# A change to a kernel

A Trainium2 kernel in raw Bass for eight cores. Each change is traced through the code before it is run; then its result is given, and at the end why.

## The inputs

From the reference program:

~~~python
D_MODEL = 1024
BATCH = 8
SEQ = 2048
DEPTH = 1
DEC_BATCH = 128
DEC_SEQ = 8
PAST_LEN = 16384
PAGE_SIZE = 128
D_A = D_MODEL
D_B = D_MODEL
K_A = 3
K_B = 31
PLE_DIM = 256
EPS = 1e-6
LN_EPS = 1e-5
SPLITS = [D_A, 2 * D_A, 3 * D_A, 4 * D_A,
          4 * D_A + D_B, 4 * D_A + 2 * D_B, 4 * D_A + 3 * D_B,
          4 * D_A + 3 * D_B + D_MODEL]
D_IN = 4 * D_A + 3 * D_B + 2 * D_MODEL
kernel_name = "hybrid_shortconv_conformer_conv_decoder_step"
def setup_inputs(seed: int = 0) -> dict:
    key = jax.random.key(seed)
    ks = jax.random.split(key, 24)
    f32 = jnp.float32
    def nrm(k, shape, scale):
        return jax.random.normal(k, shape, f32) * scale
    return {
        "x_prompt": nrm(ks[0], (BATCH, SEQ, D_MODEL), 1.0),
        "x_sample": nrm(ks[1], (DEC_BATCH, DEC_SEQ, D_MODEL), 1.0),
        "state_conv_a": nrm(ks[2], (DEPTH, DEC_BATCH, K_A - 1, D_A), 1.0),
        "state_conv_b": nrm(ks[3], (DEPTH, DEC_BATCH, K_B - 1, D_B), 0.5),
        "p_prompt": nrm(ks[4], (DEPTH, BATCH, SEQ, PLE_DIM), 1.0),
        "p_sample": nrm(ks[5], (DEPTH, DEC_BATCH, DEC_SEQ, PLE_DIM), 1.0),
        "g_mix": 1.0 + nrm(ks[6], (DEPTH, D_MODEL), 0.02),
        "w_in": nrm(ks[7], (DEPTH, D_MODEL, D_IN), D_MODEL ** -0.5),
        "w_conv_a": nrm(ks[8], (DEPTH, K_A, D_A), K_A ** -0.5),
        "w_out_a": nrm(ks[9], (DEPTH, D_A, D_MODEL), D_A ** -0.5),
        "w_conv_b": nrm(ks[10], (DEPTH, K_B, D_B), K_B ** -0.5),
        "b_conv_b": nrm(ks[11], (DEPTH, D_B), 0.02),
        "ln_g": 1.0 + nrm(ks[12], (DEPTH, D_B), 0.02),
        "ln_b": nrm(ks[13], (DEPTH, D_B), 0.02),
        "w_out_b": nrm(ks[14], (DEPTH, D_B, D_MODEL), D_B ** -0.5),
        "w_o": nrm(ks[15], (DEPTH, D_MODEL, D_MODEL), D_MODEL ** -0.5),
        "w_pe": nrm(ks[16], (DEPTH, PLE_DIM, D_MODEL), PLE_DIM ** -0.5),
        "g_ple": 1.0 + nrm(ks[17], (DEPTH, D_MODEL), 0.02),
        "w_pg": nrm(ks[18], (DEPTH, D_MODEL, D_MODEL), D_MODEL ** -0.5),
        "g_final": 1.0 + nrm(ks[19], (D_MODEL,), 0.02),
    }
~~~

## The kernel

This version passes the check below. Parts that the changes do not touch are left out, as marked.

~~~python
import contextlib
import itertools
import numpy as np
import concourse.bass as bass
import concourse.mybir as mybir
from concourse.bass_utils import run_bass_kernel_spmd
F32 = mybir.dt.float32
BF16 = mybir.dt.bfloat16
AF = mybir.ActivationFunctionType
ALU = mybir.AluOpType
D = 1024
NCH = 8
KB = 31
EPS = 1e-6
LN_EPS = 1e-5
NTOK = 2176
V_GMIX, V_GPLE, V_BCONV, V_LNG, V_LNB = 0, 8, 16, 24, 32
V_WCA = 40
NV = 64
NPH = 8
NBL = 256
NQ = 8
NLAG = 5
NWIN = 336
CHUNKS = [(0, 512), (512, 512), (1024, 512), (1536, 512), (2048, 128)]
class Sched:
    def __init__(self, nc):
        self.nc = nc
        self.ops = []
        self.last_writer = {}
        self.readers = {}
        self.chan_count = {}
        self.inherit = {}
    def alias(self, new, old):
        got = set()
        for r in old:
            w = self.last_writer.get(r)
            if w is not None:
                got.add(w)
            got.update(self.readers.get(r, {}).values())
            got |= self.inherit.get(r, set())
        for r in new:
            self.inherit[r] = self.inherit.get(r, set()) | got
    def add(self, eng, fn, reads=(), writes=(), dma=None):
        idx = len(self.ops)
        chan = eng if dma is None else ("dma", dma)
        deps = set()
        raw = set()
        for r in reads:
            w = self.last_writer.get(r)
            if w is not None:
                deps.add(w)
                raw.add(w)
        for r in writes:
            deps |= self.inherit.pop(r, set())
            w = self.last_writer.get(r)
            if w is not None:
                deps.add(w)
            for rd in self.readers.get(r, {}).values():
                deps.add(rd)
        keep = set()
        for d in deps:
            o = self.ops[d]
            if o["chan"] == eng and dma is None:
                if eng == "pe":
                    continue
            keep.add(d)
        for r in reads:
            self.readers.setdefault(r, {})[chan] = idx
        for r in writes:
            self.last_writer[r] = idx
            self.readers[r] = {}
        seq = None
        if dma is not None:
            seq = self.chan_count.get(chan, 0) + 1
            self.chan_count[chan] = seq
        self.ops.append(dict(eng=eng, chan=chan, fn=fn, deps=keep, dma=dma, seq=seq,
                             signal=dma is not None))
        for d in keep:
            self.ops[d]["signal"] = True
        return idx
    def emit(self, final_wait_eng="sp"):
        nc = self.nc
        ops = self.ops
        cnt = {}
        for o in ops:
            if o["dma"] is None and o["signal"]:
                cnt[o["chan"]] = cnt.get(o["chan"], 0) + 1
                o["seq"] = cnt[o["chan"]]
        chans = []
        for o in ops:
            if o["signal"] and o["chan"] not in chans:
                chans.append(o["chan"])
        with contextlib.ExitStack() as st:
            sems = {}
            for c in chans:
                nm = "s_" + (c if isinstance(c, str) else "d_" + str(c[1]))
                sems[c] = st.enter_context(nc.semaphore(nm))
            block = st.enter_context(nc.Block())
            final = {}
            for o in ops:
                if o["dma"] is not None:
                    final[o["chan"]] = o["seq"] * 16
            def run(engname, e):
                waited = {}
                for o in ops:
                    if o["eng"] != engname:
                        continue
                    need = {}
                    for d in o["deps"]:
                        od = ops[d]
                        v = od["seq"] * (16 if od["dma"] is not None else 1)
                        if v > need.get(od["chan"], 0):
                            need[od["chan"]] = v
                    for c, v in need.items():
                        if waited.get(c, 0) >= v:
                            continue
                        e.wait_ge(sems[c], v)
                        waited[c] = v
                    ins = o["fn"](e)
                    if o["signal"]:
                        ins.then_inc(sems[o["chan"]], 16 if o["dma"] is not None else 1)
                if engname == final_wait_eng:
                    for c, v in final.items():
                        if waited.get(c, 0) < v:
                            e.wait_ge(sems[c], v)
            @block.tensor
            def _(e):
                run("pe", e)
            @block.scalar
            def _(e):
                run("act", e)
            @block.vector
            def _(e):
                run("dve", e)
            @block.gpsimd
            def _(e):
                run("pool", e)
            @block.sync
            def _(e):
                run("sp", e)
def build_program():
    nc = bass.Bass("TRN2", target_bir_lowering=False)
    def din(name, shape):
        return nc.dram_tensor(name, shape, F32, kind="ExternalInput").ap()
    def dout(name, shape):
        return nc.dram_tensor(name, shape, F32, kind="ExternalOutput").ap()
# ... lines 148 to 163 left out
    y_d = dout("y", [NTOK, D])
# ... lines 165 to 169 left out
    vd = [nc.dram_tensor(f"vd{j}", [128, 2048], BF16, kind="Internal").ap() for j in range(NCH)]
    vsd = [nc.dram_tensor(f"vsd{j}", [128, 128], BF16, kind="Internal").ap() for j in range(NCH)]
    csd = [nc.dram_tensor(f"csd{j}", [128, 128], F32, kind="Internal").ap() for j in range(NCH)]
    with contextlib.ExitStack() as st:
        BASE = 16512
        SIZE = 229344 - BASE
        st.enter_context(nc.sbuf_tensor("arena", [128, SIZE - 64], mybir.dt.uint8))
        size_of = {F32: 4, BF16: 2}
        def at(name, shape, dt, off):
            n = size_of[dt]
            for s in shape[1:]:
                n *= s
            assert off % 32 == 0 and off + n <= SIZE - 64, (name, off, n)
            return nc.alloc_sbuf_tensor_at("t_" + name, shape, dt, offset=BASE + off)
        cur = [0]
        def take(n):
            o = cur[0]
            cur[0] += (n + 31) // 32 * 32
            return o
        def sb(name, shape, dt):
            n = size_of[dt]
            for s in shape[1:]:
                n *= s
            return at(name, shape, dt, take(n))
# ... lines 194 to 202 left out
        mhalf = sb("mhalf", [128, 1], F32)
# ... lines 204 to 206 left out
        ssq = sb("ssq", [128, 64], F32)
        msq = sb("msq", [128, 64], F32)
        rsd = sb("rsd", [128, 64], F32)
# ... lines 210 to 218 left out
        NRING = 8
        o_ring = cur[0]
        ring = [sb(f"ring{i}", [128, NCH, 128], BF16) for i in range(NRING)]
        NTMP = 8
# ... lines 223 to 225 left out
        NVST = 4
# ... lines 227 to 229 left out
        NWP = 3
# ... lines 231 to 235 left out
        EARLY = ["tw"] + [f"vst{i}" for i in range(NVST)] + [f"v80{c}" for c in "zph"] + [f"v80p{q}" for q in range(NQ)]
        MID = EARLY + [f"v81{c}" for c in "zph"] + [f"v81p{q}" for q in range(NQ)] + [f"Wp{i}" for i in range(NWP)]
        LATE = MID + [f"c8{i}" for i in range(NC8)] + [f"c8s{i}" for i in range(2)] + [f"vs8{i}" for i in range(2)]
# ... lines 239 to 244 left out
        SX_RES = [f"sx{si}" for si in range(4)] + ["sxh", "sextsh", "sextsn", "bzh"]
# ... lines 246 to 248 left out
        YA_RES = [f"ya{j}_{si}" for j in range(NCH) for si in range(5)]
        cur[0] = max(cur[0], o_s2end)
        o_r4 = o_cb + 4 * NTOK * 4
        NXS = 6
        xs1 = [at(f"x1{i}", [128, D], F32, o_r4 + 4096 * i) for i in range(NXS)]
        NXB = 4
# ... lines 255 to 257 left out
        A = [at(f"A{i}", [128, D], F32, o) for i, o in enumerate((o_uT[2], o_uT[2] + 4096, o_ya, o_ya + 4096))]
# ... lines 259 to 262 left out
        wpe_t = at("wpe_t", [128, 2, D], BF16, o_X + 8192)
        B = [at(f"B{i}", [128, D], F32, o_ya + 4096 * (2 + i)) for i in range(2)]
        yt = [at(f"yt{i}", [128, D], F32, o_ya + 4096 * (4 + i)) for i in range(2)]
        gfin = at("gfin", [128, D], F32, o_ya + 4096 * 6)
        pT = [at(f"pT{i}", [128, 2, 128], BF16, o) for i, o in enumerate((o_hista, o_hista + 512, o_uT[3] + 6144))]
        ps = st.enter_context(nc.psum_tensor("ps", [128, 8, 512], F32))
        psb = ps.bitcast(BF16)
        S = Sched(nc)
        free_banks = list(range(8))
        def balloc():
            return free_banks.pop(0)
        def bfree(*bs):
            free_banks.extend(bs)
        def two(b0, b1, c0, c1, step=1):
            lo, hi = min(b0, b1), max(b0, b1)
            return ps[:, lo:hi + 1:hi - lo, c0:c1:step]
        def balloc2():
            age, lo = min((max(free_banks.index(b), free_banks.index(b + 1)), b) for b in free_banks if b + 1 in free_banks)
            free_banks.remove(lo)
            free_banks.remove(lo + 1)
            return lo, lo + 1
        tmp_ctr = [0]
        def talloc():
            k = tmp_ctr[0] % NTMP
            tmp_ctr[0] += 1
            return k
        SWQ = 6
        swq_ctr = [0]
        def swq():
            r = f"swq{swq_ctr[0] % SWQ}"
            swq_ctr[0] += 1
            return r
        def pdma(out, in_, reads, writes, key):
            S.add("pool", lambda e: e.dma_start(out=out, in_=in_), reads=reads, writes=list(writes) + [swq()], dma=key)
        def sdma(out, in_, reads, writes, key):
            S.add("sp", lambda e: e.dma_start(out=out, in_=in_), reads=reads, writes=writes, dma=key)
        WL, WG = [], []
        def add_group(srcs):
            WG.append(list(range(len(WL), len(WL) + len(srcs))))
            for sap in srcs:
                WL.append((sap, len(WG) - 1))
        def wcol(c0, j):
            return w_in[8 * c0 + j]
# ... lines 306 to 331 left out
        def pump(maxn=8):
            n = 0
            while n < maxn and ring_free and wnext[0] < len(WL):
                t = wnext[0]
                wnext[0] += 1
                n += 1
                k = ring_free.pop(0)
                slot_of[t] = k
                pdma(ring[k].rearrange("p k m -> p (k m)"), WL[t][0], [], [f"ring{k}"], f"ring{k}")
        def wgroup():
            g = gnext[0]
            gnext[0] += 1
            assert all(t in slot_of for t in WG[g]), "weight tile not prefetched"
            return g, [slot_of[t] for t in WG[g]]
        def wdone(g):
            for t in WG[g]:
                ring_free.append(slot_of[t])
            pump()
        def mm8(b, k_ring, rhs_fn, rhs_res_fn, n):
            for k in range(NCH):
                S.add("pe", lambda e, k=k: e.matmul(ps[:, b, 0:n], lhsT=ring[k_ring][:, k, :], rhs=rhs_fn(k),
                                                    start=(k == 0), stop=(k == NCH - 1)),
                      reads=[f"ring{k_ring}"] + rhs_res_fn(k), writes=[f"ps{b}"])
        def proj(b, k_ring, si, o=0, n=None):
            n = n or CHUNKS[si][1]
            tt = range(4 * si + o // 128, 4 * si + (o + n) // 128)
            res = [f"uT{t}" for t in tt], [f"uT{t}" for t in tt] + [f"uTh{t}" for t in tt]
            mm8(b, k_ring, lambda k: uT[si][:, k, o:o + n], lambda k: res[k // 4], n)
        stat_ctr = [0]
        def rms_stats(src_ap, src_res, junk_ap, junk_res):
            c = stat_ctr[0] % 64
            stat_ctr[0] += 1
            S.add("act", lambda e: e.activation(out=junk_ap, in_=src_ap, func=AF.Square, accum_out=ssq[:, c:c + 1]),
                  reads=src_res, writes=list(junk_res) + [f"ssq{c}"])
            S.add("pool", lambda e: e.tensor_scalar(out=msq[:, c:c + 1], in0=ssq[:, c:c + 1], scalar1=1.0 / D,
                                                    scalar2=EPS, op0=ALU.mult, op1=ALU.add),
                  reads=[f"ssq{c}"], writes=[f"msq{c}"])
            S.add("pool", lambda e: e.tensor_tensor(out=rsd[:, c:c + 1], in0=msq[:, c:c + 1], in1=mhalf[:, 0:1],
                                                    op=ALU.pow),
                  reads=[f"msq{c}", "mhalf"], writes=[f"rsd{c}"])
            return rsd[:, c:c + 1], f"rsd{c}"
        def vcol(off, j):
            return vecs[:, off + j:off + j + 1]
        TILES = [16] + list(range(16))
        xnext = [0]
        def s1_load(i, reads=()):
            assert i == xnext[0]
            xnext[0] += 1
            t = TILES[i]
            sdma(xs1[i % NXS][:], x_d[128 * t:128 * t + 128, :], reads, [f"x1{i % NXS}"], f"x1{i % NXS}")
# ... lines 382 to 389 left out
        def busy(n):
            b = balloc()
            for _ in range(n):
                S.add("pe", lambda e: e.matmul(ps[:, b, :], lhsT=xb1[3][:, 0:128], rhs=xb1[3][:, 0:512], start=True, stop=True),
                      reads=["xb13"], writes=[f"ps{b}"])
            bfree(b)
        busy(16)
        s1st = {}
        def parts(i):
            return [(0, 512), (512, 512)] if i < 3 else [(0, D)]
        def s1_a1(i):
            if i < len(TILES):
                xq, bq = i % NXS, i % NXB
                s1st[i] = rms_stats(xs1[xq][:], [f"x1{xq}"], xb1[bq][:], [f"xb1{bq}", f"xb1h{bq}"])
        def s1_a2(i):
            if i >= len(TILES):
                return
            xq, bq = i % NXS, i % NXB
            rs_ap, rs_res = s1st[i]
            for c, w in parts(i):
                S.add("act", lambda e, c=c, w=w: e.activation(out=xb1[bq][:, c:c + w], in_=xs1[xq][:, c:c + w], func=AF.Copy,
                                                              scale=rs_ap),
                      reads=[f"x1{xq}", rs_res], writes=[f"xb1{bq}" if c == 0 else f"xb1h{bq}"])
            while NXS <= xnext[0] <= i + NXS and xnext[0] < len(TILES):
                s1_load(xnext[0])
# ... lines 415 to 436 left out
        def vsd_store(j):
            pdma(vsd[j], vkeep_s[:, j, :], [f"vkeep_s{j}"], [f"vsd{j}"], f"vsd{j % 4}")
# ... lines 439 to 475 left out
        def hist_load(j):
            s = j % 2
            pdma(v8[s][:, :, 260:340], h8_d[j], [], [f"v8{s}h"], f"v8{s}h")
        def conv_load(j):
            s = j % 2
            if j >= 2:
                hist_load(j)
            if j < 7:
                sdma(v8[s][:, :, 4:260], vd[j].rearrange("c (a m) -> (c a) m", m=NBL).rearrange("(q r) m -> r q m", r=128),
                     [f"vd{j}_{si}" for si in range(4)], [f"v8{s}p"], f"v8{s}p")
            else:
                for q in range(NQ):
                    sdma(v8[s][:, q, 4:260], vrow[16 * q:16 * q + 16, :].rearrange("c (a m) -> c a m", m=NBL),
                         [f"vst{i}" for i in range(NVST)], [f"v8{s}p"] if q == 0 else [f"v8{s}p{q}"], f"v8{s}p{q}")
        def vs_load(j):
            s = j % 2
            sdma(vs8[s][:], vsd[j].rearrange("c (a m) -> (c a) m", m=16).rearrange("(q r) m -> r q m", r=128),
                 [f"vsd{j}"], [f"vs8{s}"], f"vs8{s}")
        def conv_samples(j):
            s = j % 2
            S.add("dve", lambda e: e.tensor_copy(out=v8[s][:, :, 264:340:5], in_=vs8[s][:]),
                  reads=[f"vs8{s}"], writes=[f"v8{s}h"])
            if j + 2 < NCH:
                vs_pend.append(j + 2)
        def w_build(j, hh):
            w = (2 * j + hh) % NWP
            c0 = (j * NQ + 4 * hh) * NLAG
            S.add("dve", lambda e: e.tensor_tensor(
                out=Wp[w].rearrange("p a (c b) -> p a c b", b=NPH),
                in0=mask.rearrange("p (c b) -> p c b", b=NPH).unsqueeze(1).to_broadcast([128, 4 * NLAG, 16, NPH]),
                in1=tw[:, c0:c0 + 4 * NLAG, :].unsqueeze(2).to_broadcast([128, 4 * NLAG, 16, NPH]), op=ALU.mult),
                reads=["tw", "mask"], writes=[f"Wp{w}"])
# ... lines 508 to 537 left out
        def w_next(k):
            if NWP <= k < 2 * NCH:
                w_build(k // 2, k % 2)
        def conv_back(j):
            sdma(cb[:, j, 2048:NTOK], csd[j], [f"csd{j}"], [f"c{j}_4"], f"cbs{j % 2}")
        def crow(j, si):
            return [f"c{j}_4"] if si == 4 else [f"cq{j}_{q}" for q in range(NQ)]
        def acc_s(j):
            for a, b, sis in ((0, 1024, (0, 1)), (1024, NTOK, (2, 3, 4))):
                if j == 0:
                    S.add("dve", lambda e, a=a, b=b: e.tensor_scalar(
                        out=accs[:, a:b], in0=cb[:, j, a:b], scalar1=vcol(V_BCONV, j), scalar2=None, op0=ALU.add),
                        reads=sum((crow(j, si) for si in sis), ["vecs"]), writes=[f"accs{si}" for si in sis])
                else:
                    S.add("dve", lambda e, a=a, b=b: e.scalar_tensor_tensor(
                        out=accs[:, a:b], in0=cb[:, j, a:b], scalar=vcol(V_BCONV, j), in1=accs[:, a:b],
                        op0=ALU.add, op1=ALU.add),
                        reads=sum((crow(j, si) for si in sis), ["vecs"]) + [f"accs{si}" for si in sis],
                        writes=[f"accs{si}" for si in sis])
# ... lines 557 to 570 left out
        def acc(j):
            acc_s(j)
            acc_q(j)
# ... lines 574 to 625 left out
        def s3_job(j, si):
# ... lines 627 to 646 left out
            if si == 3:
                S.add("pool", lambda e: e.tensor_copy(out=sx[:, 0:2, 1:NBL], in_=sx[:, 8:10, 0:NBL - 1]),
                      reads=["sx3"], writes=["sxh"])
                S.add("pool", lambda e: e.tensor_copy(out=skeep[:, j, :].unsqueeze(2), in_=sx[:, 8:10, NBL - 1:NBL]),
                      reads=["sx3"], writes=[f"skeep{j}"])
            if si == 4:
                S.add("pool", lambda e: e.tensor_copy(out=skeep_s[:, j, :], in_=sexts[:, 128:160]),
                      reads=["sextsn"], writes=[f"skeep_s{j}"])
            tz = talloc()
            S.add("act", lambda e: e.activation(out=tmp[tz][:, 0:n], in_=ps[:, bz, 0:n], func=AF.Silu),
                  reads=[f"ps{bz}"], writes=[f"tmp{tz}"])
            if si == 3:
                zap, zres = bzh[:, 0:n], "bzh"
            else:
                zap, zres = tmp[tz][:, 0:n], f"tmp{tz}"
            S.add("dve", lambda e: e.tensor_tensor(out=zap, in0=ps[:, bb, 0:n], in1=tmp[tz][:, 0:n], op=ALU.mult),
                  reads=[f"ps{bb}", f"tmp{tz}"], writes=[zres])
            bfree(bh, bc, bz, bb)
            if si != 3:
                taps(j, si, zap, zres)
# ... lines 667 to 669 left out
        def s4_pre(j, si):
            off, n = CHUNKS[si]
            tx = talloc()
            S.add("dve", lambda e: e.scalar_tensor_tensor(
                out=tmp[tx][:, 0:n], in0=cb[:, j, off:off + n], scalar=vcol(V_BCONV, j), in1=accq[:, off:off + n],
                op0=ALU.add, op1=ALU.mult),
                reads=crow(j, si) + [f"cr{j}_{si}", f"accq{si}", "vecs"], writes=[f"tmp{tx}"])
            S.add("dve", lambda e: e.tensor_tensor(
# ... lines 678 to 683 left out
        def s4_job(j, si):
            off, n = CHUNKS[si]
            if j not in s4w:
                s4w[j] = wgroup()
            g, (kz,) = s4w[j]
            pz = balloc()
            proj(pz, kz, si)
            if si == 4:
                wdone(g)
            tx, tb = s4x[j, si], talloc()
            S.add("act", lambda e: e.activation(out=tmp[tb][:, 0:n], in_=ps[:, pz, 0:n], func=AF.Silu),
                  reads=[f"ps{pz}"], writes=[f"tmp{tb}"])
            S.add("dve", lambda e: e.tensor_tensor(
                out=cbb[:, j, 2 * off:2 * off + n], in0=tmp[tx][:, 0:n], in1=tmp[tb][:, 0:n], op=ALU.mult),
                reads=[f"tmp{tx}", f"tmp{tb}"], writes=[f"yb{j}_{si}", f"cr{j}_{si}"])
            bfree(pz)
        s5w = {}
        def s5_job(j, si):
            off, n = CHUNKS[si]
            if j not in s5w:
                s5w[j] = wgroup()
            g, (kga, kgb, ka, kbb) = s5w[j]
            pga, pgb, pya, pyb = [balloc() for _ in range(4)]
            proj(pga, kga, si)
            proj(pgb, kgb, si)
            mm8(pya, ka, lambda k: yaT[:, k, off:off + n], lambda k: [f"ya{k}_{si}"], n)
            mm8(pyb, kbb, lambda k: cbb[:, k, 2 * off:2 * off + n], lambda k: [f"yb{k}_{si}"], n)
            if si == 4:
                wdone(g)
            ta, tb = talloc(), talloc()
            for p, t in ((pga, ta), (pgb, tb)):
                S.add("act", lambda e, p=p, t=t: e.activation(out=tmp[t][:, 0:n], in_=ps[:, p, 0:n], func=AF.Sigmoid),
                      reads=[f"ps{p}"], writes=[f"tmp{t}"])
            for p, t in ((pya, ta), (pyb, tb)):
                S.add("dve", lambda e, p=p, t=t: e.tensor_tensor(out=tmp[t][:, 0:n], in0=ps[:, p, 0:n],
                                                                 in1=tmp[t][:, 0:n], op=ALU.mult),
                      reads=[f"ps{p}", f"tmp{t}"], writes=[f"tmp{t}"])
            S.add("dve", lambda e: e.tensor_tensor(
                out=cbb[:, j, 2 * off + n:2 * off + 2 * n], in0=tmp[ta][:, 0:n], in1=tmp[tb][:, 0:n], op=ALU.add),
                reads=[f"tmp{ta}", f"tmp{tb}", f"cr{j}_{si}"], writes=[f"m{j}_{si}"])
            bfree(pga, pgb, pya, pyb)
        s6 = {}
        def s6_x(t):
            q = t % 3
            sdma(xs[q][:], x_d[128 * t:128 * t + 128, :], [], [f"xs{q}"], f"xs{q}")
        def s6_p(t):
            pdma(pT[t % 3][:], pT_d[:, :, 128 * t:128 * t + 128], [], [f"pT{t % 3}"], f"pT{t % 3}")
        def s6_A(t):
            si = 4 if t == 16 else t // 4
            o, n = CHUNKS[si]
            mcol = 2 * o + n + 128 * t - o
            q, x, w = t % 3, t % 2, t % 4
            b0, b1 = balloc2()
            for h, b in enumerate((b0, b1)):
                for k in range(NCH):
                    S.add("pe", lambda e, h=h, b=b, k=k: e.matmul(
                        ps[:, b, :], lhsT=cbb[:, k, mcol:mcol + 128], rhs=wo_t[:, k, 512 * h:512 * h + 512],
                        start=(k == 0), stop=(k == NCH - 1)),
                        reads=[f"m{k}_{si}", f"wo{k // 4}"], writes=[f"ps{b}"])
            S.add("dve", lambda e: e.tensor_tensor(
                out=A[w].rearrange("p (h d) -> p h d", h=2), in0=two(b0, b1, 0, 512),
                in1=xs[q].rearrange("p (h d) -> p h d", h=2), op=ALU.add),
                reads=[f"ps{b0}", f"ps{b1}", f"xs{q}"], writes=[f"A{w}"])
            bfree(b0, b1)
            S.add("dve", lambda e: e.tensor_tensor(out=xb[x][:], in0=A[w][:], in1=gple[:], op=ALU.mult),
                  reads=[f"A{w}", "gple"], writes=[f"xb{x}"])
            S.add("sp", lambda e: e.dma_start_transpose(out=u2T[q][:], in_=xb[x][:]),
                  reads=[f"xb{x}"], writes=[f"u2T{q}"], dma=f"u2T{q}")
            s6[t] = rms_stats(A[w][:], [f"A{w}"], xs[q][:], [f"xs{q}"])
        def s6_Cpe(t):
            x = t % 2
            g0, g1 = balloc2()
            e0, e1 = balloc2()
            for h, b in enumerate((g0, g1)):
                for k in range(NCH):
                    S.add("pe", lambda e, h=h, b=b, k=k: e.matmul(
                        ps[:, b, :], lhsT=u2T[t % 3][:, k, :], rhs=wpg_t[:, k, 512 * h:512 * h + 512],
                        start=(k == 0), stop=(k == NCH - 1)),
                        reads=[f"u2T{t % 3}", f"wpg{k // 4}"], writes=[f"ps{b}"])
            for h, b in enumerate((e0, e1)):
                for k in range(2):
                    S.add("pe", lambda e, h=h, b=b, k=k: e.matmul(
                        ps[:, b, :], lhsT=pT[t % 3][:, k, :], rhs=wpe_t[:, k, 512 * h:512 * h + 512],
                        start=(k == 0), stop=(k == 1)),
                        reads=[f"pT{t % 3}", "wpe"], writes=[f"ps{b}"])
            rs_ap, rs_res = s6[t]
            S.add("act", lambda e: e.activation(out=B[x].rearrange("p (h d) -> p h d", h=2), in_=two(g0, g1, 0, 512),
                                                func=AF.Sigmoid, scale=rs_ap),
                  reads=[f"ps{g0}", f"ps{g1}", rs_res], writes=[f"B{x}"])
            bfree(g0, g1)
            return e0, e1
        def s6_Cend(t, eb):
            e0, e1 = eb
            x, w = t % 2, t % 4
            bv = B[x].rearrange("p (h d) -> p h d", h=2)
            S.add("dve", lambda e: e.tensor_tensor(out=bv, in0=two(e0, e1, 0, 512), in1=bv, op=ALU.mult),
                  reads=[f"ps{e0}", f"ps{e1}", f"B{x}"], writes=[f"B{x}"])
            bfree(e0, e1)
            S.add("dve", lambda e: e.tensor_tensor(out=B[x][:], in0=B[x][:], in1=A[w][:], op=ALU.add),
                  reads=[f"B{x}", f"A{w}"], writes=[f"B{x}"])
        def s6_sum(t):
            x = t % 2
            s6["y", t] = rms_stats(B[x][:], [f"B{x}"], yt[x][:], [f"yt{x}"])
        def s6_out(t):
            x = t % 2
            rs_ap, rs_res = s6["y", t]
            S.add("dve", lambda e: e.scalar_tensor_tensor(out=yt[x][:], in0=B[x][:], scalar=rs_ap, in1=gfin[:],
                                                          op0=ALU.mult, op1=ALU.mult),
                  reads=[f"B{x}", rs_res, "gfin"], writes=[f"yt{x}"])
            sdma(y_d[128 * t:128 * t + 128, :], yt[x][:], [f"yt{x}"], [], f"yt{x}")
        def s6_last(t):
            x, w = t % 2, t % 4
            parts = [(0, 512), (512, 256), (768, 256)]
            ebs = balloc2()
            rs_ap, rs_res = s6[t]
            for h, b in enumerate(ebs):
                for k in range(2):
                    S.add("pe", lambda e, h=h, b=b, k=k: e.matmul(
                        ps[:, b, :], lhsT=pT[t % 3][:, k, :], rhs=wpe_t[:, k, 512 * h:512 * h + 512],
                        start=(k == 0), stop=(k == 1)),
                        reads=[f"pT{t % 3}", "wpe"], writes=[f"ps{b}"])
            gbs = [balloc() for _ in parts]
            for (o, n), b in zip(parts, gbs):
                for k in range(NCH):
                    S.add("pe", lambda e, o=o, n=n, b=b, k=k: e.matmul(
                        ps[:, b, 0:n], lhsT=u2T[t % 3][:, k, :], rhs=wpg_t[:, k, o:o + n],
                        start=(k == 0), stop=(k == NCH - 1)),
                        reads=[f"u2T{t % 3}", f"wpg{k // 4}"], writes=[f"ps{b}"])
            c = stat_ctr[0] % 64
            stat_ctr[0] += len(parts)
            def sig(i):
                (o, n), b = parts[i], gbs[i]
                S.add("act", lambda e: e.activation(out=B[x][:, o:o + n], in_=ps[:, b, 0:n], func=AF.Sigmoid, scale=rs_ap),
                      reads=[f"ps{b}", rs_res], writes=[f"B{x}h{i}"])
            def comb(i):
                (o, n), b = parts[i], ebs[parts[i][0] // 512]
                S.add("dve", lambda e: e.tensor_tensor(out=B[x][:, o:o + n], in0=ps[:, b, o % 512:o % 512 + n],
                                                       in1=B[x][:, o:o + n], op=ALU.mult),
                      reads=[f"ps{b}", f"B{x}h{i}"], writes=[f"B{x}h{i}"])
                S.add("dve", lambda e: e.tensor_tensor(out=B[x][:, o:o + n], in0=B[x][:, o:o + n], in1=A[w][:, o:o + n],
                                                       op=ALU.add),
                      reads=[f"B{x}h{i}", f"A{w}"], writes=[f"B{x}h{i}"])
            def sqr(i):
                o, n = parts[i]
                S.add("act", lambda e: e.activation(out=yt[x][:, o:o + n], in_=B[x][:, o:o + n], func=AF.Square,
                                                    accum_out=ssq[:, c + i:c + i + 1]),
                      reads=[f"B{x}h{i}"], writes=[f"yt{x}h{i}", f"ssq{c + i}"])
                S.add("pool", lambda e: e.tensor_scalar(
                    out=msq[:, c + i:c + i + 1], in0=ssq[:, c + i:c + i + 1], scalar1=1.0 / D,
                    scalar2=EPS if i == 0 else msq[:, c + i - 1:c + i], op0=ALU.mult, op1=ALU.add),
                    reads=[f"ssq{c + i}"] + ([f"msq{c + i - 1}"] if i else []), writes=[f"msq{c + i}"])
            sig(0)
            s6_sum(t - 1)
            comb(0)
            sig(1)
            sig(2)
            sqr(0)
            comb(1)
            comb(2)
            sqr(1)
            sqr(2)
            s6_out(t - 1)
            cl = c + len(parts) - 1
            S.add("pool", lambda e: e.tensor_tensor(out=rsd[:, c:c + 1], in0=msq[:, cl:cl + 1], in1=mhalf[:, 0:1],
                                                    op=ALU.pow),
                  reads=[f"msq{cl}", "mhalf"], writes=[f"rsd{c}"])
            for h in range(2):
                hs = slice(512 * h, 512 * h + 512)
                rr = [f"B{x}h0"] if h == 0 else [f"B{x}h1", f"B{x}h2"]
                yr = [f"yt{x}h0"] if h == 0 else [f"yt{x}h1", f"yt{x}h2"]
                S.add("dve", lambda e, hs=hs: e.scalar_tensor_tensor(
                    out=yt[x][:, hs], in0=B[x][:, hs], scalar=rsd[:, c:c + 1], in1=gfin[:, hs], op0=ALU.mult, op1=ALU.mult),
                    reads=rr + [f"rsd{c}", "gfin"], writes=yr)
                sdma(y_d[128 * t:128 * t + 128, hs], yt[x][:, hs], yr, [], f"yl{h}")
            bfree(*gbs, *ebs)
        s1_a1(0)
        s1_load(2, ["ssq0"])
        pump(2)
        s1_a2(0)
        s1_b(0)
        busy(10)
        nxt = [7]
        def s1_step():
            i = nxt[0]
            if i < len(TILES):
                nxt[0] += 1
                s1_b(i)
                s1_a2(i + 1)
                s1_a1(i + 2)
        def s1_load5():
            s1_load(5, ["ssq2"])
        def piece(j, i):
            if i == 0:
                s2_proj(j, 4)
            else:
                s2_proj(j, 0, 128 * (i - 1), 128)
        s1_a1(1)
        s1_load(3, ["ssq1"])
        s1_load(4, ["rsd1"])
        pump(2)
        s1_a2(1)
        FIRST = [(0, 0), (s1_b, 1), (busy, 4), (s1_a1, 2), (s1_load5, None), (0, 1), (s1_a2, 2), (1, 0), (1, 1), (s1_b, 2),
                 (busy, 4), (s1_a1, 3), (0, 2), (s1_a2, 3), (1, 2), (2, 0), (s1_b, 3), (s1_a1, 4), (2, 1), (s1_a2, 4),
                 (2, 2), (0, 3), (s1_b, 4), (s1_a1, 5), (1, 3), (s1_a2, 5), (2, 3), (0, 4), (s1_b, 5), (s1_a1, 6), (1, 4),
                 (s1_a2, 6), (2, 4), (3, 0), (s1_b, 6), (s1_a1, 7), (3, 1), (s1_a2, 7), (3, 2), (s1_a1, 8), (3, 3), (3, 4)]
        for f, i in FIRST:
            if f in (0, 1, 2, 3):
                piece(f, i)
            elif i is None:
                f()
            else:
                f(i)
        PIECES = []
        PIECES += [(1, 0, 256, (1, 0, 1, 0)), (1, 256, 256, (1, 1, 1, 0)), (2, 0, 256, (1, 1, 0, 1)),
                   (2, 256, 256, (1, 0, 1, 0)), (3, 0, 512, (0, 0, 0, 0))]
        builds = [(0, 0), (0, 1), (1, 0)]
        for p, (si, o, n, prep) in enumerate(PIECES):
            for j in range(4):
                if si == 3 and 1 <= j < 3:
# ... lines 903 to 913 left out
            if p == 0:
                S.add("pool", lambda e: e.memset(onesf, 1.0), writes=["onesf"])
                S.add("pool", lambda e: e.memset(epsc[:], LN_EPS), writes=["epsc"])
                for i in range(2):
                    S.add("pool", lambda e, i=i: e.memset(v8[i][:, :, 0:4], 0.0), writes=[f"v8{i}z"])
                for j in range(4):
                    vsd_store(j)
                pdma(mask[:], mask_d, [], ["mask"], "mask")
                pdma(tw.rearrange("p a b -> p (a b)"), tw_d, [], ["tw"], "tw")
                sdma(hista[:], sa_d, [], ["hista"], "hista")
        S.alias([f"cq{q}_{g}" for q in range(4, 8) for g in range(NQ)] + [f"c{q}_4" for q in range(4, 8)], X1_RES)
        jobs = [(j, si) for j in range(4, 8) for si in (4, 0, 1, 2, 3)]
        halves = [(j, h) for j in range(NCH) for h in range(2)]
        POS = [2, 3, 4, 5, 6, 7, 8, 9, 11, 13, 16, 18]
# ... lines 928 to 930 left out
        def half():
            k = hk[0]
            j, h = halves[k]
            hk[0] += 1
            conv_half(j, h)
            if h == 0 and j >= 1:
                conv_back(j - 1)
            if h == 1 and j + 2 < NCH:
                pend.append(j + 2)
        def half_end(k):
            w_next(k + NWP)
            j, h = halves[k]
            if h == 1 and j >= 2:
                acc_s(j - 2)
            if h == 0 and j >= 3:
                acc_q(j - 3)
        owed = []
        for i, (j, si) in enumerate(jobs):
            for c in range(6):
                if POS[2 * c] - (c > 0) == i:
# ... lines 951 to 961 left out
            while pend and (pend[0] < j or (pend[0] == j and si == 3)):
                conv_load(pend.pop(0))
            if i == len(jobs) - 3:
                conv_samples(6)
        while owed:
            half_end(owed.pop(0))
        for _ in range(2):
            half()
            half_end(hk[0] - 1)
        S.alias(SX_RES, EARLY)
        S.add("pool", lambda e: e.memset(sx[:, 0:2, 0:1], 0.0), writes=["sxh"])
        conv_samples(7)
        s3_job(0, 3)
        for _ in range(2):
            half()
            half_end(hk[0] - 1)
        S.alias([f"ya{j}_{si}" for j in range(5) for si in range(5)], MID)
        S.alias([f"ya{j}_{si}" for j in range(5, 8) for si in range(5)], LATE)
        s3_job(0, 0)
        conv_back(7)
# ... lines 982 to 994 left out
        s3_job(1, 4)
        sdma(ncbp_d, vkeep.rearrange("p a b -> p (a b)"), [f"vkeep{j}" for j in range(NCH)], [], "o_ncbp")
        sdma(ncbs_new_d, vkeep_s.rearrange("p a b -> p (a b)"), [f"vkeep_s{j}" for j in range(NCH)], ["vkdone"], "o_ncbs")
        todo = weave[10:]
        for i, (kind, j, si) in enumerate(todo):
            if kind == "a":
                for nx in itertools.takewhile(lambda w: w[0] == "b", todo[i + 1:]):
                    s4_pre(*nx[1:])
                s3_job(j, si)
            else:
                s4_job(j, si)
        sdma(ncap_d, skeep.rearrange("p a b -> p (a b)"), [f"skeep{j}" for j in range(NCH)], [], "o_ncap")
        sdma(ncas_d, skeep_s.rearrange("p a b -> p (a b)"), [f"skeep_s{j}" for j in range(NCH)], [], "o_ncas")
        sdma(ncbs_hist_d, sbh_d, [], [], "o_hist")
        ACC = [f"acc{c}{si}" for c in "sq" for si in range(5)]
        S.alias(["wo0", "wo1"], ACC)
        S.alias(["wpe", "xs0", "xs1"], SX_RES)
        S.alias(["pT0", "pT1"], ["hista"])
        for j in range(NCH - 1):
            for si in range(5):
# ... lines 1015 to 1017 left out
            if j == 2:
                pdma(wpe_t[:], w_pe, [], ["wpe"], "wpe")
            if j == 5:
                s6_x(0)
                s6_x(1)
                s6_p(0)
                s6_p(1)
        j = NCH - 1
        s5_job(j, 0)
        s5_job(j, 1)
        S.alias(["wpg0", "wpg1"], [f"uT{t}" for t in range(8)])
        for h in range(2):
            pdma(wpg_t[:, 4 * h:4 * h + 4, :], w_pg[:, 4 * h:4 * h + 4, :], [], [f"wpg{h}"], f"wpg{h}")
        assert {0, 1, 3, 4} <= set(ring_free)
        S.alias(["gple"], ["ring0", "ring1"])
        S.alias(["xb0"], ["ring3"])
        S.alias(["xb1"], ["ring4"])
        S.alias(["u2T0", "u2T1"], ["vkdone"] + [f"vkeep_s{i}" for i in range(NCH)])
        sdma(gple[:], gple_d, [], ["gple"], "gple")
        s5_job(j, 2)
        S.alias(["A0", "A1"], [f"uT{t}" for t in range(8, 12)])
        s6_A(0)
        s5_job(j, 3)
        S.alias(["u2T2", "xs2", "pT2"], [f"uT{t}" for t in range(12, 16)])
        s6_x(2)
        s6_p(2)
        s6_A(1)
        s5_job(j, 4)
        S.alias(["A2", "A3", "B0", "B1", "yt0", "yt1", "gfin"], YA_RES)
        sdma(gfin[:], gfin_d, [], ["gfin"], "gfin")
        s6_x(3)
        s6_A(2)
        s6_x(4)
        NT = NTOK // 128
        for t in range(NT - 1):
            eb = s6_Cpe(t)
            if t + 3 < NT:
                s6_p(t + 3)
            s6_Cend(t, eb)
            if t < NT - 2:
                s6_sum(t)
            if t + 5 < NT:
                s6_x(t + 5)
            if t + 3 < NT:
                s6_A(t + 3)
            if t < NT - 2:
                s6_out(t)
        x = (NT - 1) % 2
        S.alias([f"B{x}h{i}" for i in range(3)], [f"B{x}"])
        S.alias([f"yt{x}h{i}" for i in range(3)], [f"yt{x}"])
        s6_last(NT - 1)
        S.emit()
    return nc
_CACHE = {}
def kernel(x_prompt, x_sample, state_conv_a, state_conv_b, p_prompt, p_sample,
           g_mix, w_in, w_conv_a, w_out_a, w_conv_b, b_conv_b, ln_g, ln_b,
           w_out_b, w_o, w_pe, g_ple, w_pg, g_final):
    f = lambda a: np.ascontiguousarray(np.asarray(a, dtype=np.float32))
    NC = 8
    def fm(v):
        return f(v).reshape(8, 128).T
    vecs = np.zeros((128, NV), np.float32)
    vecs[:, V_GMIX:V_GMIX + 8] = fm(g_mix[0])
    vecs[:, V_GPLE:V_GPLE + 8] = fm(g_ple[0])
    vecs[:, V_BCONV:V_BCONV + 8] = fm(b_conv_b[0])
    vecs[:, V_LNG:V_LNG + 8] = fm(ln_g[0])
    vecs[:, V_LNB:V_LNB + 8] = fm(ln_b[0])
    vecs[:, V_WCA:V_WCA + 24] = f(w_conv_a[0]).reshape(3, 8, 128).transpose(2, 1, 0).reshape(128, 24)
    bylag = np.zeros((D, 7 + 40), np.float32)
    bylag[:, 7:7 + KB] = f(w_conv_b[0])[::-1].T
    tw = np.zeros((NCH * NQ, 16, NPH, NLAG * NPH), np.float32)
    for a in range(NPH):
        tw[:, :, a, :] = bylag[:, 7 - a:47 - a].reshape(NCH * NQ, 16, NLAG * NPH)
    tw = f(tw.reshape(NCH * NQ, 128, NLAG * NPH).transpose(1, 0, 2).reshape(128, -1))
    mask = f(np.repeat(np.repeat(np.eye(16, dtype=np.float32), NPH, axis=0), NPH, axis=1))
    gple = np.ascontiguousarray(np.broadcast_to(f(g_ple[0])[None, :], (128, D)))
    gfin = np.ascontiguousarray(np.broadcast_to(f(g_final)[None, :], (128, D)))
    vecs = f(np.concatenate([vecs, np.eye(128, dtype=np.float32)], axis=1))
    def cols(w):
        n = w.shape[1] // 128
        return f(f(w).reshape(8, 128, n, 128).transpose(2, 1, 0, 3).reshape(n, 128, D))
    def rows(w):
        return f(f(w).reshape(-1, 128, D).transpose(1, 0, 2))
    shared = dict(w_in=cols(w_in[0]), w_oa=cols(w_out_a[0]), w_ob=cols(w_out_b[0]), w_o=rows(w_o[0]),
                  w_pg=rows(w_pg[0]), w_pe=rows(w_pe[0]), tw=tw, mask=mask, vecs=vecs, gfin=gfin, gple=gple)
    def phases(a):
        return f(a).reshape(NBL, NPH, -1).transpose(1, 0, 2).reshape(NPH * NBL, -1)
# ... lines 1105 to 1108 left out
    for c in range(NC):
# ... lines 1110 to 1114 left out
        p = np.concatenate([phases(p_prompt[c]), ps_], axis=0)
        m["pT"] = f(p.reshape(NTOK, 2, 128).transpose(2, 1, 0))
        m["sa"] = f(sa[s0:s0 + 16].transpose(2, 1, 0).reshape(8, 128, 32).transpose(1, 0, 2))
        hist = np.zeros((16, 40, D), np.float32)
# ... lines 1119 to 1122 left out
        in_maps.append(m)
    if "nc" not in _CACHE:
        _CACHE["nc"] = build_program()
    res = run_bass_kernel_spmd(_CACHE["nc"], in_maps, core_ids=list(range(NC)))
    R = res.results
    def unphase(y):
        return y.reshape(NPH, NBL, D).transpose(1, 0, 2).reshape(NPH * NBL, D)
# ... lines 1130 to 1144 left out
~~~

## The check

Each version is built for the chip and then run in the instruction-level simulator with its race detector on. The run must end, and the outputs must be finite and agree with the reference within bounds. A version can fail by a data race, a semaphore race, a deadlock, NaN or inf, wrong values, a read of memory that it has not written, or a refusal by the build. The simulator fills memory that was never written with NaN and refuses most reads of bytes that still belong to an earlier tile.

## Change 1, to the kernel above

~~~diff
--- before.py
+++ after.py
@@ -791,71 +791,98 @@
                                                           op0=ALU.mult, op1=ALU.mult),
                   reads=[f"B{x}", rs_res, "gfin"], writes=[f"yt{x}"])
             sdma(y_d[128 * t:128 * t + 128, :], yt[x][:], [f"yt{x}"], [], f"yt{x}")
-        def s6_last(t):
-            x, w = t % 2, t % 4
-            parts = [(0, 512), (512, 256), (768, 256)]
-            ebs = balloc2()
-            rs_ap, rs_res = s6[t]
-            for h, b in enumerate(ebs):
-                for k in range(2):
-                    S.add("pe", lambda e, h=h, b=b, k=k: e.matmul(
-                        ps[:, b, :], lhsT=pT[t % 3][:, k, :], rhs=wpe_t[:, k, 512 * h:512 * h + 512],
-                        start=(k == 0), stop=(k == 1)),
-                        reads=[f"pT{t % 3}", "wpe"], writes=[f"ps{b}"])
-            gbs = [balloc() for _ in parts]
-            for (o, n), b in zip(parts, gbs):
+        def s6_tail(t):
+            ta, tb = t - 1, t
+            parts = {ta: [(0, 512), (512, 512)], tb: [(0, 512), (512, 256), (768, 256)]}
+            gb, eb, cc = {}, {}, {}
+            def gates(t, i):
+                o, n = parts[t][i]
+                b = gb[t, i] = balloc()
                 for k in range(NCH):
-                    S.add("pe", lambda e, o=o, n=n, b=b, k=k: e.matmul(
+                    S.add("pe", lambda e, k=k: e.matmul(
                         ps[:, b, 0:n], lhsT=u2T[t % 3][:, k, :], rhs=wpg_t[:, k, o:o + n],
                         start=(k == 0), stop=(k == NCH - 1)),
                         reads=[f"u2T{t % 3}", f"wpg{k // 4}"], writes=[f"ps{b}"])
-            c = stat_ctr[0] % 64
-            stat_ctr[0] += len(parts)
-            def sig(i):
-                (o, n), b = parts[i], gbs[i]
+            def emb(t):
+                for h in range(2):
+                    b = eb[t, h] = balloc()
+                    for k in range(2):
+                        S.add("pe", lambda e, h=h, b=b, k=k: e.matmul(
+                            ps[:, b, :], lhsT=pT[t % 3][:, k, :], rhs=wpe_t[:, k, 512 * h:512 * h + 512],
+                            start=(k == 0), stop=(k == 1)),
+                            reads=[f"pT{t % 3}", "wpe"], writes=[f"ps{b}"])
+            def sig(t, i):
+                (o, n), b, x = parts[t][i], gb[t, i], t % 2
+                rs_ap, rs_res = s6[t]
                 S.add("act", lambda e: e.activation(out=B[x][:, o:o + n], in_=ps[:, b, 0:n], func=AF.Sigmoid, scale=rs_ap),
                       reads=[f"ps{b}", rs_res], writes=[f"B{x}h{i}"])
-            def comb(i):
-                (o, n), b = parts[i], ebs[parts[i][0] // 512]
+            def comb(t, i):
+                (o, n), b, x, w = parts[t][i], eb[t, parts[t][i][0] // 512], t % 2, t % 4
                 S.add("dve", lambda e: e.tensor_tensor(out=B[x][:, o:o + n], in0=ps[:, b, o % 512:o % 512 + n],
                                                        in1=B[x][:, o:o + n], op=ALU.mult),
                       reads=[f"ps{b}", f"B{x}h{i}"], writes=[f"B{x}h{i}"])
                 S.add("dve", lambda e: e.tensor_tensor(out=B[x][:, o:o + n], in0=B[x][:, o:o + n], in1=A[w][:, o:o + n],
                                                        op=ALU.add),
                       reads=[f"B{x}h{i}", f"A{w}"], writes=[f"B{x}h{i}"])
-            def sqr(i):
-                o, n = parts[i]
+            def sqr(t, i):
+                (o, n), x = parts[t][i], t % 2
+                if t not in cc:
+                    cc[t] = stat_ctr[0] % 64
+                    stat_ctr[0] += 3
+                c, last = cc[t] + i, i == len(parts[t]) - 1
                 S.add("act", lambda e: e.activation(out=yt[x][:, o:o + n], in_=B[x][:, o:o + n], func=AF.Square,
-                                                    accum_out=ssq[:, c + i:c + i + 1]),
-                      reads=[f"B{x}h{i}"], writes=[f"yt{x}h{i}", f"ssq{c + i}"])
+                                                    accum_out=ssq[:, c:c + 1]),
+                      reads=[f"B{x}h{i}"], writes=[f"yt{x}h{i}", f"ssq{c}"])
                 S.add("pool", lambda e: e.tensor_scalar(
-                    out=msq[:, c + i:c + i + 1], in0=ssq[:, c + i:c + i + 1], scalar1=1.0 / D,
-                    scalar2=EPS if i == 0 else msq[:, c + i - 1:c + i], op0=ALU.mult, op1=ALU.add),
-                    reads=[f"ssq{c + i}"] + ([f"msq{c + i - 1}"] if i else []), writes=[f"msq{c + i}"])
-            sig(0)
-            s6_sum(t - 1)
-            comb(0)
-            sig(1)
-            sig(2)
-            sqr(0)
-            comb(1)
-            comb(2)
-            sqr(1)
-            sqr(2)
-            s6_out(t - 1)
-            cl = c + len(parts) - 1
-            S.add("pool", lambda e: e.tensor_tensor(out=rsd[:, c:c + 1], in0=msq[:, cl:cl + 1], in1=mhalf[:, 0:1],
-                                                    op=ALU.pow),
-                  reads=[f"msq{cl}", "mhalf"], writes=[f"rsd{c}"])
-            for h in range(2):
-                hs = slice(512 * h, 512 * h + 512)
-                rr = [f"B{x}h0"] if h == 0 else [f"B{x}h1", f"B{x}h2"]
-                yr = [f"yt{x}h0"] if h == 0 else [f"yt{x}h1", f"yt{x}h2"]
-                S.add("dve", lambda e, hs=hs: e.scalar_tensor_tensor(
-                    out=yt[x][:, hs], in0=B[x][:, hs], scalar=rsd[:, c:c + 1], in1=gfin[:, hs], op0=ALU.mult, op1=ALU.mult),
-                    reads=rr + [f"rsd{c}", "gfin"], writes=yr)
-                sdma(y_d[128 * t:128 * t + 128, hs], yt[x][:, hs], yr, [], f"yl{h}")
-            bfree(*gbs, *ebs)
+                    out=msq[:, c:c + 1], in0=ssq[:, c:c + 1], scalar1=1.0 / D,
+                    scalar2=EPS if i == 0 else msq[:, c - 1:c], op0=ALU.mult, op1=ALU.add),
+                    reads=[f"ssq{c}"] + ([f"msq{c - 1}"] if i else []), writes=[f"msq{c}"])
+                if last:
+                    S.add("pool", lambda e: e.tensor_tensor(out=rsd[:, c:c + 1], in0=msq[:, c:c + 1], in1=mhalf[:, 0:1],
+                                                            op=ALU.pow),
+                          reads=[f"msq{c}", "mhalf"], writes=[f"rsd{c}"])
+            def out(t):
+                x, c = t % 2, cc[t] + len(parts[t]) - 1
+                for h in range(2):
+                    hs = slice(512 * h, 512 * h + 512)
+                    ii = [i for i, (o, n) in enumerate(parts[t]) if o // 512 == h]
+                    S.add("dve", lambda e, hs=hs: e.scalar_tensor_tensor(
+                        out=yt[x][:, hs], in0=B[x][:, hs], scalar=rsd[:, c:c + 1], in1=gfin[:, hs],
+                        op0=ALU.mult, op1=ALU.mult),
+                        reads=[f"B{x}h{i}" for i in ii] + [f"rsd{c}", "gfin"], writes=[f"yt{x}h{i}" for i in ii])
+                    sdma(y_d[128 * t:128 * t + 128, hs], yt[x][:, hs], [f"yt{x}h{i}" for i in ii], [], f"yl{t % 2}{h}")
+            def halves_of(x):
+                S.alias([f"B{x}h{i}" for i in range(3)], [f"B{x}"])
+                S.alias([f"yt{x}h{i}" for i in range(3)], [f"yt{x}"])
+            gates(ta, 0)
+            gates(ta, 1)
+            emb(ta)
+            emb(tb)
+            gates(tb, 0)
+            gates(tb, 1)
+            halves_of(ta % 2)
+            sig(ta, 0)
+            sig(ta, 1)
+            bfree(gb[ta, 0], gb[ta, 1])
+            gates(tb, 2)
+            s6_sum(ta - 1)
+            comb(ta, 0)
+            comb(ta, 1)
+            s6_out(ta - 1)
+            halves_of(tb % 2)
+            sqr(ta, 0)
+            sqr(ta, 1)
+            sig(tb, 0)
+            sig(tb, 1)
+            comb(tb, 0)
+            sig(tb, 2)
+            sqr(tb, 0)
+            comb(tb, 1)
+            comb(tb, 2)
+            sqr(tb, 1)
+            sqr(tb, 2)
+            out(ta)
+            out(tb)
         s1_a1(0)
         s1_load(2, ["ssq0"])
         pump(2)
@@ -1049,23 +1076,20 @@
         s6_A(2)
         s6_x(4)
         NT = NTOK // 128
-        for t in range(NT - 1):
+        for t in range(NT - 2):
             eb = s6_Cpe(t)
             if t + 3 < NT:
                 s6_p(t + 3)
             s6_Cend(t, eb)
-            if t < NT - 2:
+            if t < NT - 3:
                 s6_sum(t)
             if t + 5 < NT:
                 s6_x(t + 5)
             if t + 3 < NT:
                 s6_A(t + 3)
-            if t < NT - 2:
+            if t < NT - 3:
                 s6_out(t)
-        x = (NT - 1) % 2
-        S.alias([f"B{x}h{i}" for i in range(3)], [f"B{x}"])
-        S.alias([f"yt{x}h{i}" for i in range(3)], [f"yt{x}"])
-        s6_last(NT - 1)
+        s6_tail(NT - 1)
         S.emit()
     return nc
 _CACHE = {}
~~~

### Trace

1. The diff, hunk by hunk.
 - `s6_last(t)` is replaced by `s6_tail(t)`, which handles two token tiles, `ta = t - 1` and `tb = t`. It touches `B`, `yt`, `A`, `u2T`, `pT`, columns of `ssq`/`msq`/`rsd`, all PSUM banks through `balloc()`, and DMA keys `yl{t % 2}{h}`.
 - The main loop runs `range(NT - 2)`, and `s6_sum`/`s6_out` inside it are guarded by `t < NT - 3`.
 - The two `S.alias` calls after the loop move into `halves_of(x)`, called once per parity. The call becomes `s6_tail(NT - 1)`.

2. Tile coverage. NTOK = 2176, so NT = 17 and the loop runs t = 0..14. `s6_Cpe`/`s6_Cend` cover 0..14, and `s6_sum`/`s6_out` cover 0..13. The tail has ta = 15 and tb = 16, and calls `s6_sum(14)` and `s6_out(14)`. The prefetches still reach the end: `s6_p(t + 3)` reaches 16 at t = 13, `s6_A(t + 3)` reaches 16 at t = 13, and `s6_x(t + 5)` reaches 16 at t = 11. The last trip, t = 14, loads nothing. Every tile 0..16 gets one output: 14 from `s6_out(ta-1)`, 15 from `out(ta)`, 16 from `out(tb)`.

3. Slots of the inputs. Tile 15 uses u2T0, pT0, A3, B1, yt1. Tile 16 uses u2T1, pT1, A0, B0, yt0. Does anything overwrite tile 15's inputs before the tail reads them? `s6_A(15)` is at t = 12. The only later `s6_A` is tile 16, which writes u2T1 and A0, and its `xb0` is not read in the tail. `s6_p(16)` writes pT1 after `s6_Cpe(13)`, the previous reader, was recorded. Both gates scales come from `s6[15]` and `s6[16]`, set in `s6_A`. All operands have a writer under the name that is read: `u2T{t % 3}`, `pT{t % 3}`, `A{w}`, `rs_res`.

4. Banks. In order: `gates(15,0)`, `gates(15,1)`, `emb(15)` twice, `emb(16)` twice, `gates(16,0)`, `gates(16,1)`. That is eight `balloc()` calls with no free between them, so all eight banks must be on the list. Are they? On entry `s6_Cpe(14)` has freed g0 and g1, `s6_Cend(14)` has freed e0 and e1, and the last `s6_A` (16) freed its pair. `s5_job` frees its four, `s4_job` its one, `s3_job` its bh, bc, bz and bb, and `busy` its one. The bodies of `conv_half`, `ln_stats`, `taps` and `s2_proj` are partly left out, so their frees cannot be confirmed; no printed line keeps a bank. The list is then empty, and `bfree(gb[ta, 0], gb[ta, 1])` gives two back before `gates(tb, 2)` pops the first.

5. Reuse of that bank. `gates(16,2)` writes `ps{b}` with b equal to `gb[15,0]`. Could it start before ScalarE has read the gate? `sig(ta, 0)` was added earlier and reads `ps{b}`, so `readers[ps{b}]["act"]` is that op. The PE matmul gets it as a dependency on another channel, and waits. Its `start=(k == 0)` clears bits over the whole bank, as the Trainium skill's PSUM page says of `first_mm`, but this group is alone in it. The other early groups each have their own bank too, so no open partial sum is hit.

6. Bank conflicts. The same page makes any two engines in one bank and quadrant at one time an error, reads included. ScalarE reads gate banks, VectorE reads `eb` banks. `comb(16,1)` and `comb(16,2)` share `eb[16,1]`, both on VectorE. First PE writes to the eight banks carry dependencies on the last readers of each `ps{b}`, `s6_Cpe(14)`'s sigmoid and `s6_Cend(14)`'s multiply among them. These reads are all recorded under the bank names. No conflict is left.

7. Renaming for tile 15. `halves_of(1)` runs before `sig(15,0)`. It collects from B1 the last writer `s6_Cend(13)` and readers `s6_sum(13)` on act and `s6_out(13)` on dve. From yt1 it collects the dve write and the output DMA of tile 13. `inherit.pop` gives these to the first write of each half name: B1h0 and B1h1 in `sig`, yt1h0 and yt1h1 in `sqr`. Index 2 is never used for tile 15, since its `parts` has two entries. Nothing writes plain `B1` or `yt1` afterwards.

8. Renaming for tile 16. B0 still holds tile 14 in the tail. If `halves_of(0)` came before `s6_out(14)`, the sigmoid could overwrite B0 under it. The order is `s6_sum(ta - 1)`, `comb`, `comb`, `s6_out(ta - 1)`, then `halves_of(tb % 2)`, then `sig(tb, 0)`. So the alias includes the act reader of B0, the dve reader of B0, and the DMA reading yt0. `sqr(tb, i)` writes yt0h{i} only with the wait on that DMA's full count.

9. Statistics columns. Printed users: 17 in stage 1, 17 in `s6_A`, 14 in loop sums, so `s6_sum(14)` takes column 48. `sqr(15,0)` sets `cc[15] = 49`, the counter goes to 52, and `cc[16] = 52`, using 52..54. `ln_stats` is left out; were it to use a few columns, c + 2 would still be far from 63. For tile 15: column 49 gets sum/D + EPS, column 50 adds the msq in 49, and `last` at i = 1 writes rsd50. `out(15)` computes c = 49 + 2 - 1 = 50. For tile 16: `last` at i = 2 gives 54, and `out` gives 52 + 3 - 1 = 54. EPS enters once in each. `msq{c - 1}` is read by name on pool, and same-engine dependencies are kept for every engine except pe.

10. Do the deferred lambdas bind the right values? In `gates`, b, o, n, t are locals of one call and k is a default. In `emb`, h, b and k are defaults. In `sqr`, c, i, o, n, x are not rebound after the adds. In `out`, `hs=hs` is a default, while x and c are constant. These close.

11. Output halves. For tile 15, `ii` is [0] for h = 0 and [1] for h = 1. For tile 16 it is [0] and [1, 2]. The dve op reads those B halves and rsd, and writes yt halves whose earlier writer is the act Square, so WAW is waited. The combine arithmetic, sigmoid·embedding + A, is unchanged, with offsets `o % 512` = 0, 0 for tile 15 and 0, 0, 256 for tile 16.

12. Semaphores and cycles. Keys yl10, yl11, yl00, yl01 are each used once, so no wait can mix two DMAs; two more semaphores than before are created. The printed keys run to some dozens, and the skill gives 256 per core. Every dependency points to an earlier op and each engine emits in list order, so no cycle can form. `emit` makes sp wait on the final count of all DMA channels, the four new ones included. Operands keep their engines: ScalarE and VectorE on PSUM, GpSimd only on SBUF columns.

13. Weighing. No fault was found. The riskiest accesses are the eight banks taken at once, covered by the frees in every printed stage, and `gates(tb, 2)` on tile 15's gate bank, closed by the `reads=[f"ps{b}", rs_res]` of `sig(ta, 0)`. The reuse of B0 and yt0 is closed by `halves_of(tb % 2)` standing after `s6_out(ta - 1)`. The remaining doubt is a bank kept by a partly omitted function. The forecast is that the version passes.

Verdict before the run: it passes the check (chance of passing: 92 in 100).

### Result

The version passed the check. It also gave the right result on a Trainium2 chip.

## Why change 1 passed

A near version was refused by the build:

~~~text
IndexError: pop from empty list
  line 1089, in build_program: s6_tail(NT - 1)
  line 859, in s6_tail: gates(tb, i)
  line 800, in gates: b = gb[t, i] = balloc()
  line 273, in balloc: return free_banks.pop(0)
~~~

From that version to this one:

~~~diff
--- before.py
+++ after.py
@@ -852,16 +852,23 @@
                         reads=[f"B{x}h{i}" for i in ii] + [f"rsd{c}", "gfin"], writes=[f"yt{x}h{i}" for i in ii])
                     sdma(y_d[128 * t:128 * t + 128, hs], yt[x][:, hs], [f"yt{x}h{i}" for i in ii], [], f"yl{t % 2}{h}")
+            def halves_of(x):
+                S.alias([f"B{x}h{i}" for i in range(3)], [f"B{x}"])
+                S.alias([f"yt{x}h{i}" for i in range(3)], [f"yt{x}"])
             gates(ta, 0)
             gates(ta, 1)
             emb(ta)
             emb(tb)
-            for i in range(3):
-                gates(tb, i)
+            gates(tb, 0)
+            gates(tb, 1)
+            halves_of(ta % 2)
             sig(ta, 0)
             sig(ta, 1)
+            bfree(gb[ta, 0], gb[ta, 1])
+            gates(tb, 2)
             s6_sum(ta - 1)
             comb(ta, 0)
             comb(ta, 1)
             s6_out(ta - 1)
+            halves_of(tb % 2)
             sqr(ta, 0)
             sqr(ta, 1)
@@ -877,5 +884,4 @@
             out(ta)
             out(tb)
-            bfree(*gb.values(), *eb.values())
         s1_a1(0)
         s1_load(2, ["ssq0"])
@@ -1084,7 +1090,4 @@
             if t < NT - 3:
                 s6_out(t)
-        for x in range(2):
-            S.alias([f"B{x}h{i}" for i in range(3)], [f"B{x}"])
-            S.alias([f"yt{x}h{i}" for i in range(3)], [f"yt{x}"])
         s6_tail(NT - 1)
         S.emit()
~~~

The tightest place is the PSUM bank list. `free_banks = list(range(8))` holds eight, and the tail takes `gates(ta, 0)`, `gates(ta, 1)`, two in `emb(ta)`, two in `emb(tb)`, then `gates(tb, 0)` and `gates(tb, 1)`: eight. The line that keeps it right is `bfree(gb[ta, 0], gb[ta, 1])` ahead of `gates(tb, 2)`. The near version ran `for i in range(3): gates(tb, i)` with nothing freed, so its ninth `balloc()` met `return free_banks.pop(0)` on an empty list. The message names exactly that call path.

Freeing early is safe because `sig(ta, 0)` is added first with `reads=[f"ps{b}", rs_res]`. `Sched.add` makes the later matmul depend on that ScalarE reader. The PSUM page of the Trainium skill says why it must: a TensorE write and a ScalarE read in one bank and quadrant together are an error.

The second risk is B0 and yt0, which tile 16 shares with tile 14. `halves_of(tb % 2)` stands after `s6_out(ta - 1)`, so the half names inherit tile 14's readers and its output DMA. The near version made both aliases before `s6_tail(NT - 1)`, which would have missed the later `s6_out(14)` readers; that is not run, since the build stopped first. The eight-bank rule comes from the code.

The trace in hindsight. The forecast was right. Steps 4 and 5 decided it: eight `balloc()` calls, then a reused bank ordered behind `sig(ta, 0)`. Step 8 closed the other real risk. No step about the change itself is false, but step 4 calls the bodies of `conv_half`, `ln_stats`, `taps` and `s2_proj` partly left out: none of them is printed at all, and the name `ln_stats` appears nowhere in the printed code. Recounted: tiles 15 and 16 remain for the tail, `s6_sum(14)` takes column 48 if the left-out code takes none, and tiles 15 and 16 then use 49 to 50 and 52 to 54. Step 4 left open whether an omitted function keeps a bank. The build's success settles it, because with one bank missing from the list the eighth `balloc()` would have failed. The column count in step 9 also rests on what the left-out code takes from `stat_ctr`; the result shows no harm from it but does not print the count.

To carry over. When a change starts a second tile's PSUM groups before the first tile's banks are released, count every allocation up to the first free against eight, and check that the freed bank's reader is already recorded. When new resource names take over a buffer, check that the alias comes after the last recorded reader of the old name.
